# A change to a kernel

A Trainium2 kernel in raw Bass. Each change is traced through the code before it is run; then its result is given, and at the end why.

## The inputs

From the reference program:

~~~python
D_MODEL = 1024
BATCH = 1
SEQ = 512
DEPTH = 2
GRID_W = 64
CTX_LEN = 256
N_BRANCH = 4
BRANCH_W = D_MODEL // 2
GDN_HEADS = 4
GDN_DK = BRANCH_W // GDN_HEADS
GDN_DV = BRANCH_W // GDN_HEADS
GDN_CONV = 4
GDN_CHUNK = 64
HY_W = BRANCH_W
HY_ORDER = 2
HY_CONV = 3
HY_EMB = 33
HY_BANDS = (HY_EMB - 1) // 2
HY_FH = 64
HY_DECAY_TARGET = 1e-2
HY_FAST_PCT = 0.3
HY_SLOW_PCT = 1.5
HY_MIN_DECAY = math.log(HY_DECAY_TARGET) / HY_SLOW_PCT
HY_MAX_DECAY = math.log(HY_DECAY_TARGET) / HY_FAST_PCT
GQA_HEADS = 4
GQA_KV = 2
GQA_HD = BRANCH_W // GQA_HEADS
DIFF_HEADS = 4
DIFF_HD = BRANCH_W // DIFF_HEADS
DIFF_QK = DIFF_HD // 2
Q_BLOCK = 128
ROPE_THETA = 10000.0
EPS = 1e-6
ALPHA = (2.0 * DEPTH) ** 0.25
BETA = (8.0 * DEPTH) ** -0.25
N_IN = (3 * GDN_HEADS * GDN_DK + 4 * GDN_HEADS + BRANCH_W + 4 * HY_W + 2 * GQA_HEADS * GQA_HD + 2 * GQA_KV * GQA_HD
        + 4 * DIFF_HEADS * DIFF_QK + DIFF_HEADS * DIFF_HD + BRANCH_W + N_BRANCH * D_MODEL)
F32 = jnp.float32
~~~

The reference program's inputs, by name, type and shape:

~~~text
x: float32 [1, 512, 1024]
c: float32 [1, 1024]
ctx: float32 [1, 256, 1024]
c_ctx: float32 [1024]
w_ada: float32 [2, 1024, 3072]
b_ada: float32 [2, 3072]
w_in: float32 [2, 1024, 11792]
gdn_conv: float32 [2, 4, 1536]
gdn_a_log: float32 [2, 2, 4]
gdn_dt_bias: float32 [2, 2, 4]
gdn_norm: float32 [2, 128]
hy_conv: float32 [2, 3, 1536]
hy_w1: float32 [2, 33, 64]
hy_b1: float32 [2, 64]
hy_w2: float32 [2, 64, 64]
hy_b2: float32 [2, 64]
hy_w3: float32 [2, 64, 64]
hy_b3: float32 [2, 64]
hy_w4: float32 [2, 64, 2048]
hy_freq: float32 [2, 64]
hy_bias: float32 [2, 2, 512]
gqa_qn: float32 [2, 128]
gqa_kn: float32 [2, 128]
diff_lam: float32 [2, 4, 64]
diff_norm: float32 [2, 128]
w_br: float32 [2, 4, 512, 1024]
w_out: float32 [2, 1024, 1024]
ln_g: float32 [2, 1024]
ln_b: float32 [2, 1024]
~~~

## The kernel

This version passes the check below. Parts that the changes do not touch are left out, as marked.

~~~python
import math
from contextlib import ExitStack
import numpy as np
import concourse.bass as bass
from concourse import mybir
D = 1024
LAT, CTX = 512, 256
TOK = LAT + CTX
DEPTH = 2
BW = D // 2
HEADS, HD = 4, 128
KV = 2
# ... lines 13 to 17 left out
P = 128
KT = D // P
LT, CT = LAT // P, CTX // P
NT = LT + CT
# ... lines 22 to 34 left out
C_ID, C_LE, C_GT, C_GE, C_LT, C_ONE, C_SWAP, C_EPS = range(8)
# ... lines 36 to 270 left out
CLASS = 4
# ... lines 272 to 281 left out
        self.eng, self.sems = eng, sems
        self.made, self.due, self.pieces, self.owner = {}, {}, 0, {}
    def done(self, ins, name):
        ins.then_inc(self.sems[name], 1)
        self.made[name] = self.made.get(name, 0) + 1
    def own(self, name):
        self.eng.wait_ge(self.sems[name], self.made[name])
    def step(self, ins, name):
        self.done(ins, name)
        self.own(name)
    def take(self, name, n=1):
        self.due[name] = self.due.get(name, 0) + n
        self.eng.wait_ge(self.sems[name], self.due[name])
# ... lines 295 to 303 left out
def trunk(nc, A, out):
    es = ExitStack()
    with es:
        def sb(name, shape, dt=f32, stack=es):
            return stack.enter_context(nc.sbuf_tensor("t_" + name, shape, dt))
        names = ("stream_used", "w_hi", "w_ready", "fence_pe", "fence_act", "fence_dve", "act_step", "dve_step",
# ... lines 310 to 312 left out
                 "cv_tap", "cv_done", "cv_silu", "q_sq", "q_sum", "q_sum_ok", "kv_t", "kv_tok",
                 "k_sum", "k_sd", "k_norm", "k_t", "k_t_ok", "ab_w", "ab_ps", "ab_f", "ab_t", "ab_z", "ab_act", "ab_g",
                 "cum_ps", "cum_exp",
                 "g_gm", "g_d", "g_ed", "g_kk", "g_qk", "g_m", "g_a", "g_c", "g_x0",
                 "g_q", "g_q_ok", "g_p", "g_pt", "g_x", "g_y", "g_yf", "g_ktail", "g_ks", "g_r", "g_vn", "g_vn_ok", "g_pre",
                 "g_oi", "g_oa", "g_o1", "g_o2", "g_su", "g_s",
# ... lines 319 to 325 stand in the diff
                 "ld_c", "ld_const", "ld_filter", "ld_par", "ld_h", "ld_part", "ld_ftab", "st_h")
        sems = {n: es.enter_context(nc.semaphore(n)) for n in names}
        bada_ld = [es.enter_context(nc.semaphore(f"bada_ld{i}")) for i in range(2)]
        raw_ld = [es.enter_context(nc.semaphore(f"raw_ld{i}")) for i in range(RAW)]
        ht_ld = [es.enter_context(nc.semaphore(f"ht_ld{i}")) for i in range(3)]
# ... lines 331 to 335 left out
        ps = es.enter_context(nc.psum_tensor("ps", [P, 8, 512], f32))
# ... lines 337 to 348 left out
        def slot(i):
            return ps[:, 2 * i:2 * i + 2, :].rearrange("p a b -> p (a b)")
        with ExitStack() as m:
            early = sb("early", [P, KT * TOK], stack=m)
        u_hi = sb("u_hi", [P, KT, TOK], f32r)
        with ExitStack() as m:
# ... lines 355 to 362 left out
        with ExitStack() as m:
# ... lines 364 to 377 left out
        ident, ones, swap = cst[:, C_ID, :], cst[:, C_ONE, :], cst[:, C_SWAP, :]
        eps = cst[:, C_EPS, 0:1]
        eps128 = cst[:, C_EPS, 1:2]
        ident64 = cst[:, C_EPS, 64:P]
        near = slice(0, 64), slice(64, P)
# ... lines 383 to 391 left out
        m_buf = oT_flat[:, 0:2 * BW].rearrange("p (d w) -> p d w", d=2)
        g_gst = oT_flat[:, 2 * BW:4 * BW].rearrange("p (d w) -> p d w", d=2)
        ktail = oT_flat[:, 4 * BW:6 * BW].rearrange("p (d w) -> p d w", d=2)
        def from_row(t, d):
            return grp[:, d, 2, :] if t % 2 else m_buf[:, d, :]
        with ExitStack() as m:
            sd = sb("sd", [P, 2, 2, 4, BW], stack=m)
            sd_ctx = sb("sd_ctx", [P, 2, 2, 2, BW], stack=m)
# ... lines 400 to 409 left out
        dec = early[:, 0:NT * BW].rearrange("p (i w) -> p i w", i=NT)
        hyb = early[0:1, 3072:4096]
        row0 = early[0:1, 4096:4096 + BW]
        uf = oT_flat[:, 0:2 * TOK].rearrange("p (a t) -> p a t", a=2)
        with ExitStack() as m:
            qT, kT = sb("g_qT", [P, HEADS, TOK], stack=m), sb("g_kT", [P, HEADS, TOK], stack=m)
            gtok = sb("gtok", [P, NT, BW], stack=m)
            state = sb("state", [P, 2, BW], stack=m)
# ... lines 418 to 421 left out
            ssq = sb("ssq", [P, 4, NT * HEADS], stack=m)
            with ExitStack() as m2:
# ... lines 424 to 428 left out
            with ExitStack() as m2:
                grp = sb("grp", [P, 2, 7, BW], stack=m2)
        ktok = acc[:, 0:NT * BW].rearrange("p (i w) -> p i w", i=NT)
        vtok = acc[:, NT * BW:2 * NT * BW].rearrange("p (i w) -> p i w", i=NT)
        with ExitStack() as m:
            z = sb("z", [P, NT, BW], stack=m)
            y = sb("y", [P, 2, 4 * BW], stack=m)
            hring = sb("hring", [P, 2, 2, 2, BW], stack=m)
            hcv_all = sb("hcv", [P, 4 * BW], stack=m)
            h_odd = sb("h_odd", [P, 2, BW], stack=m)
            h_gst = sb("h_gst", [P, 2, BW], stack=m)
# ... lines 440 to 446 left out
        hw = oT[:, :, 0:LAT].rearrange("p (a b) t -> p a b t", a=2)
        with ExitStack() as m:
            aq = sb("aq", [P, HEADS, TOK], stack=m)
            ak = sb("ak", [P, HEADS, TOK], stack=m)
            av = sb("av", [P, NT, BW], stack=m)
            atok = sb("atok", [P, NT, BW], stack=m)
            tabs = sb("tabs", [P, 2, LAT], stack=m)
            prob = sb("prob", [P, 4, TOK], stack=m)
            pT = sb("pT", [P, 2, TOK], stack=m)
            asc = sb("asc", [P, 2, NT * HEADS], stack=m)
            amx = sb("amx", [P, 3, 8], stack=m)
            lamt = sb("lamt", [P, DQK], stack=m)
# ... lines 459 to 464 stand in the diff
            yv = sb("yv", [P, TOK], stack=m)
            sg = sb("sg", [P, KT, TOK], stack=m)
            sil_s = sb("sil_s", [P, max(SCAN_SILU), TOK], stack=m)
        with ExitStack() as m:
            mb_hi = sb("mb_hi", [P, KT - EARLY, TOK], f32r, m)
# ... lines 470 to 480 left out
        def segs(full):
            return ((0, LAT), (LAT, TOK)) if full else ((0, LAT),)
        def cuts(full):
            return ((0, 0, HALF), (1, HALF, TOK)) if full else ((0, 0, LAT),)
        def wide(i, full):
            return ps[:, 2 * i:2 * i + 2, 0:HALF] if full else ps[:, 2 * i, 0:LAT]
        def folded(x, full):
            return x.rearrange("p (a b) -> p a b", a=2) if full else x
        def tiles(full):
            return NT if full else LT
# ... lines 491 to 495 left out
        def tokens_of(x, base, nt, b):
            if nt == LT:
                return x[:, base + b:base + LAT:CLASS]
# ... lines 499 to 548 left out
        def items(l):
            return [(h, q) for h in range(HEADS) for q in range(tiles(l == 0))]
        def tile_at(l, diff, x):
            return x if diff else GQA_TILES[l][x]
        def value_slot(diff, x):
            return 2 + x % 2 if diff else 2
        def keys(q):
            return (0, TOK) if q < LT else (LAT, TOK)
        def by_head(x):
            return x.rearrange("p (h c) -> p h c", h=HEADS)
        def over_heads(m):
            return m.unsqueeze(1).broadcast_to([m.shape[0], HEADS, m.shape[1]])
        SCAN_PHASES = NT * 11
        def gate_units(l):
            return KT * len(segs(l == 0))
# ... lines 564 to 570 left out
        def scan_banks(l):
            n = len(segs(l == 0))
            return (6, 7) + (7,) * (n * (scan_tiles(l) - LAST_TILES - first_tiles(l))) + (6, 7) * n
        def first_tiles(l):
            return 2 // len(segs(l == 0))
# ... lines 576 to 579 left out
        def halves_by(l, p, phases, n):
            return 2 * p if p < 2 else 4 + (p - 2) * (2 * n * len(segs(l == 0)) - 4) // (phases - 4)
        block = es.enter_context(nc.Block())
        @block.sync
        def _(sp):
            at, spectra = [0], [0]
            def load(dst, src, name):
                sp.dma_start(dst, src).then_inc(sems[name], 16)
# ... lines 588 to 597 left out
            def class_table(dst, name):
                x = A["fwd"][0].rearrange("(q r) (c k f) -> q r c k f", r=CLASS, c=2, k=LT)
                for k in range(LT):
                    load(dst[32 * k:32 * k + 32, :, :, :], x[:, :, :, k, :], name)
            def parity_table(dst, name):
                x = A["fwd"][4][:, 0:2 * CTX].rearrange("p (c t f) -> p c t f", c=2, t=CT)
                y = dst.rearrange("p (r c f) -> p r c f", r=2, c=2)
# ... lines 605 to 637 left out
            def outputs(l):
                for i in range(tiles(l == 0)):
                    dst = A["h1"] if l == 0 else out
                    if l and i == LT - 1:
                        for n in range(2):
                            c = slice(512 * n, 512 * n + 512)
                            sp.wait_ge(sems["wo_end"], n + 1)
                            sp.dma_start(dst[P * i:P * i + P, c], acc_t[:, i, c]).then_inc(sems["st_h"], 16)
                        continue
                    sp.wait_ge(sems["wo_out"], (NT if l else 0) + i + 1)
                    sp.dma_start(dst[P * i:P * i + P, :], acc_t[:, i, :]).then_inc(sems["st_h"], 16)
# ... lines 649 to 789 left out
        def _(pool):
            for c, s in enumerate(CONV_AT):
# ... lines 792 to 796 left out
                hi, lo = conv_slot(c)
# ... lines 798 to 806 left out
        def _(pe):
            ln = Lane(pe, sems)
            at, nslot, spectra, freed, owner = [0], [0], [0], {}, {}
            def claim(*banks):
                for b in banks:
                    if b in owner:
                        name, n = owner.pop(b)
                        pe.wait_ge(sems[name], n)
            def lend(name, *banks):
                freed[name] = freed.get(name, 0) + 1
                for b in banks:
                    owner[b] = (name, freed[name])
# ... lines 819 to 827 left out
            def mm3(o, lh, ll, rh, rl, first, last):
                pe.matmul(o, lh, rh, start=first, stop=False)
                pe.matmul(o, lh, rl, start=False, stop=False)
                return pe.matmul(o, ll, rh, start=False, stop=last)
# ... lines 832 to 857 left out
            def project(full, reader, first=False):
# ... lines 859 to 861 left out
                hi, lo = piece()
# ... lines 863 to 870 left out
            def gate_steps(l, banks, n=WOVEN):
                x = 0
                for j in range(n):
                    hi, lo = piece()
# ... lines 875 to 1221 left out
            def out_norm(l, tok):
                ln.take("on_x", tiles(l == 0))
                for h in range(HEADS):
                    spread(lambda t: tok[:, t, h * P:(h + 1) * P], tiles(l == 0), 2 + h % 2, "on_t", "on_ok")
            def merge(l, n):
# ... lines 1227 to 1233 left out
                for p in range(4):
                    hi, lo = piece()
                    for dd in range(2):
                        i = 2 + dd
                        claim(2 * i, 2 * i + 1)
                        for k in range(BT):
                            for e, a, b in cuts(full):
                                c0 = (dd * BT + k) * P
                                last = mm3(ps[:, 2 * i + e, 0:b - a], hi[:, c0:c0 + P], lo[:, c0:c0 + P],
# ... lines 1243 to 1245 left out
            def hyena(l):
                full = l == 0
                def to_tok(o, j, conv, i=2):
# ... lines 1249 to 1252 left out
                    spread(lambda t: tokens_of(hcv[:, j % 2, :], 0, LT, t) if t < LT else
                           tokens_of(hcv[:, j % 2, :], LAT, CT, t - LT), tiles(full), i, "hy_tr", "hy_z")
                def forward(m):
                    for lo, name, reader in ((2, "f_fo", "hy_oc"), (0, "f_ev", "hy_ps")):
                        at = forward_at(0, m) + lo
                        claim(at, at + 1)
                        for r in range(lo, lo + 2):
                            for e in range(2):
                                last = pe.matmul(ps[:, at + r - lo, e * 256:e * 256 + 256], htab[:, r, e, :],
# ... lines 1262 to 1277 left out
                def inverse_ctx(i):
                    claim(6, 7)
                    for j in range(4):
                        for r in range(2):
                            for e in range(2):
                                y0 = (2 * r + e) * BW + j * P
# ... lines 1284 to 1339 left out
            def attend(l, diff):
                full = l == 0
                nqk = 8 if diff else 6
                def after(j):
                    if j >= nqk:
                        ln.take("at_vc")
                        spread(lambda t: pT[:, j % 2, t * P:(t + 1) * P], NT, value_slot(diff, j), "at_vt", "at_vtok")
                        return
                    if diff:
                        lend("at_qk")
# ... lines 1350 to 1369 stand in the diff
                        after(j - 1)
                its = items(l)
                nh = 2 if diff else 1
                def scores(n):
                    h, q = its[n]
                    ka, kb = keys(q)
                    for c in range(nh):
                        i = (n * nh + c) % 2
                        claim(2 * i, 2 * i + 1)
# ... lines 1379 to 1386 stand in the diff
                    nk = (keys(its[n][1])[1] - keys(its[n][1])[0]) // P
                    ln.take("at_norm")
                    claim(4, 5)
                    for t in range(nk):
                        last = pe.transpose(slot(2)[:, t * P:(t + 1) * P],
                                            prob[:, n * nh % (2 * nh), t * P:(t + 1) * P], ident)
                    ln.done(last, "at_pt")
                    lend("at_pt_ok", 4, 5)
                def weigh(n):
# ... lines 1396 to 1400 left out
                    for t in range(t0, NT):
                        p_t = pT[:, n % 2, (t - t0) * P:(t - t0 + 1) * P]
# ... lines 1403 to 1410 left out
                def main():
                    yield
                    after(nqk + (3 if diff else 1))
                    ln.take("at_qk", nqk)
                    ln.take("at_vtok", 4 if diff else 2)
# ... lines 1416 to 1428 left out
            def project_out(l):
                full, kept = l == 0, []
                for kind, a, b in projecting(l):
# ... lines 1432 to 1440 left out
                    if kind == "out":
# ... lines 1442 to 1444 left out
                        hi, lo = piece()
                        kept.append((hi, lo))
                        for x, i in enumerate(halves(l)[h]):
# ... lines 1448 to 1450 left out
                            for kk in range(2):
                                k = 2 * b + kk
                                last = mm3(ps[:, bank, :], *mixed(k, slice(i * P, (i + 1) * P)),
                                           hi[:, kk * 512:(kk + 1) * 512], lo[:, kk * 512:(kk + 1) * 512],
                                           k == 0, k == KT - 1)
                        ln.done(last, "stream_used")
                    if kind == "held":
                        bank = out_bank(l, 1, b, a - 2)
                        claim(bank)
                        for k in range(KT):
                            hi, lo = kept[4 * b + k // 2]
                            c = slice(k % 2 * 512, k % 2 * 512 + 512)
                            last = mm3(ps[:, bank, :], *mixed(k, slice(a * P, (a + 1) * P)), hi[:, c], lo[:, c],
# ... lines 1464 to 1470 left out
            for l in range(DEPTH):
# ... lines 1472 to 1490 left out
                out_norm(l, atok)
# ... lines 1492 to 1496 left out
        def _(act):
# ... lines 1498 to 1519 left out
            def gate_evacs(l, banks, stage, n=WOVEN):
                x = 0
                for j in range(n):
                    for _, a, b in cuts(l == 0):
# ... lines 1524 to 1526 left out
                        whole = x % len(segs(l == 0)) == 0
# ... lines 1528 to 1562 left out
            def run(o, i, f, **kw):
                return act.activation(o, i, f, **kw)
            def width(full):
                return TOK if full else LAT
# ... lines 1567 to 1578 left out
            def open_layer(l):
# ... lines 1580 to 1585 left out
                for kind, a, b in opening(l):
                    if kind == "net":
                        sine(l, a)
                        if a == 0 and l == 0:
                            for dst, src in filter_inputs(l):
                                act.dma_start(dst, src).then_inc(sems["ld_filter"], 16)
                        if a == 1 and l == 0:
                            for dst, src in context_decays():
                                act.dma_start(dst, src).then_inc(sems["ld_par"], 16)
                            for i in range(FIRST_TILES):
                                act.dma_start(acc_t[:, i, :], residual(l, i)).then_inc(sems["ld_h"], 16)
                        if a == 2 and l == 0:
                            act.dma_start(cst[:, 1:8, :], A["cst"][:, 1:8, :]).then_inc(sems["ld_c"], 16)
                            for dst, src in latent_decays():
                                act.dma_start(dst, src).then_inc(sems["ld_h"], 16)
# ... lines 1601 to 1647 left out
                    if kind == "u":
# ... lines 1649 to 1652 left out
                        for r, (c, d) in enumerate(segs(True)):
                            last = run(uf[:, a % 2, c:d], slot(u_slot(l, a))[:, c:d], ACT.Identity,
                                       scale=mod[:, 8 + a, r:r + 1], bias=mod[:, a, r:r + 1])
# ... lines 1656 to 1659 left out
            def gdn_project(l, evacs):
                def tok(j):
                    if j < 4:
                        return
                    h, dst = j % 4, ktok if j < 8 else vtok
# ... lines 1665 to 1667 left out
                for j in range(12):
# ... lines 1669 to 1671 left out
                    ln.done(run(folded(gcv[:, j % 2, 0:w], full), next_wide(full), ACT.Copy,
                                scale=par[:, 4 * j + 1:4 * j + 2]), "cv_tap")
# ... lines 1674 to 1777 left out
            def out_norm(l, ss, w, evacs, staged):
                n = HEADS * tiles(l == 0)
                for _ in segs(l == 0):
                    next(evacs)
                ln.take("on_ss")
                ln.done(run(ss[:, 1, 0:n], ss[:, 0, 0:n], ACT.Sqrt, scale=1.0 / HD, bias=eps), "on_sd")
                for _ in evacs:
                    last = "the tiles behind the last round"
                for h in range(HEADS):
# ... lines 1787 to 1790 left out
                    ln.done(run(oT[:, h, 0:width(l == 0)], slot(2 + h % 2)[:, 0:width(l == 0)], ACT.Copy, scale=w),
                            "on_ok")
            def merge(l, n):
                w = width(l == 0)
# ... lines 1795 to 1811 left out
            def conv_tap(l, ftile, j, last=False):
                w = width(l == 0)
# ... lines 1814 to 1819 left out
                ln.done(run(folded(hcv[:, j % 2, 0:w], l == 0), s, ACT.Copy, scale=par[:, c:c + 1]), "cv_tap")
            def hyena(l):
                w = width(l == 0)
                def tok(j, i=2):
                    nt = tiles(l == 0)
                    ln.take("hy_tr")
                    ln.done(run(z[:, 0:nt, j * P:(j + 1) * P],
                                slot(i)[:, 0:w].rearrange("p (t c) -> p t c", t=nt), ACT.Copy), "hy_z")
                def results(st, j):
                    t0, nt, parts = (LT, CT, 2) if st else (0, LT, CLASS)
                    o0 = inverse_at(st, j)
                    ln.done(run(oT[:, j, t0 * P:(t0 + nt) * P].rearrange("p (s r) -> p r s", r=parts),
                                ps_flat[:, o0:o0 + nt * P].rearrange("p (r s) -> p r s", r=parts), ACT.Copy), "hy_inv")
# ... lines 1833 to 1841 left out
                for o in range(2):
                    for j in range(2, 4):
# ... lines 1844 to 1849 left out
                        if j == 2 and o == 0:
                            act.wait_ge(sems["ld_ftab"], 16 * (23 if l else 14))
                            ln.done(run(hinv[:, :, :, :],
                                        y[:, 1, 0:2 * LAT].rearrange("p (e s r) -> p e r s", e=2, r=CLASS), ACT.Copy),
# ... lines 1854 to 1886 left out
            def attend(l, diff):
                nqk, nv = (8, 4) if diff else (6, 2)
                def late(j):
                    if j >= nqk:
                        v = j - nqk
                        ln.take("at_vt")
                        ln.done(run(av[:, :, v * P:(v + 1) * P],
                                    slot(value_slot(diff, j))[:, 0:TOK].rearrange("p (t c) -> p t c", t=NT), ACT.Copy),
# ... lines 1895 to 1903 stand in the diff
                    ln.own("at_xw")
                    act.wait_ge(sems["at_qk"], qk0 + j)
                    for r in range(2):
                        act.dma_start(prob[r:P:2, 2 + j % 2, 0:LAT], pT[1 - r:P:2, j % 2, 0:LAT])\
                            .then_inc(sems["at_sw"], 16)
                qk0 = ln.due.get("at_qk", 0)
                for j in range(nqk + nv):
                    full = l == 0 or tile_at(l, diff, j) >= 4
                    w = width(full)
                    pieces_used()
                    s = next_wide(full)
                    moved = folded(pT[:, j % 2, 0:w], full)
                    if j >= 2:
                        if j - 2 < nqk:
                            act.wait_ge(sems["at_qk"], qk0 + j - 1)
                        else:
                            act.wait_ge(sems["at_vt"], ln.due.get("at_vt", 0))
                    if j >= nqk:
                        ln.done(run(moved, s, ACT.Copy), "at_vc")
                    elif diff:
                        ln.done(run(moved, s, ACT.Copy, scale=DQK ** -0.5 if j < 4 else 1.0), "at_xw")
                    else:
                        c = PAR_QN if tile_at(l, diff, j) < 4 else PAR_KN
                        ln.done(run(moved, s, ACT.Copy, scale=par[:, c:c + 1]), "at_xw")
                        ln.done(run(folded(prob[:, j % 2, 0:w], full), s, ACT.Square), "at_sq")
                    if j:
                        late(j - 1)
                    if j < nqk:
                        neighbours(j)
                    if diff and j == 0:
                        ln.take("at_ssq")
# ... lines 1935 to 1940 stand in the diff
                its = items(l)
                nh = 2 if diff else 1
                def exps(n):
                    h, q = its[n]
                    nk = keys(q)[1] - keys(q)[0]
                    if n >= 2:
                        act.wait_ge(sems["at_pt"], pt0 + n - 1)
                    for c in range(nh):
                        i = n * nh + c
                        ln.take("at_max")
                        sc = 1.0 if diff else asc[:, 1, q * HEADS + h:q * HEADS + h + 1]
                        ln.done(run(prob[:, i % (2 * nh), 0:nk], slot(i % 2)[:, 0:nk], ACT.Exp, scale=sc,
                                    bias=amx[:, 0, 4 + i % 4:5 + i % 4], accum_out=amx[:, 1, i % 4:i % 4 + 1]), "at_exp")
                def put(n):
# ... lines 1955 to 1958 left out
                    ln.done(run(pT[:, n % 2, 0:nk], slot(2)[:, 0:nk], ACT.Copy), "at_pt_ok")
                pt0, pv0 = ln.due.get("at_pt", 0), ln.due.get("at_pv", 0)
                def main():
                    yield
                    late(nqk + nv - 1)
# ... lines 1964 to 1974 left out
                evacs = gate_evacs(l, (7,), a_gst)
# ... lines 1976 to 1978 left out
            def project_out(l):
                full = l == 0
                for k in range(EARLY, 0 if full else KT):
                    act.wait_ge(sems["mg_acc"], KT * (4 * DEPTH - 1) + k + 1)
                    ln.done(run(mixed(k, slice(0, LAT))[0], acc_f[:, k, 0:LAT], ACT.Copy), "wo_x")
# ... lines 1984 to 1996 left out
            for l in range(DEPTH):
# ... lines 1998 to 2016 left out
                out_norm(l, ass, lam[:, 6:7], evacs, False)
# ... lines 2018 to 2022 left out
        def _(dve):
# ... lines 2024 to 2028 left out
            def width(full):
                return TOK if full else LAT
            def tt(o, a, b, op):
                return dve.tensor_tensor(o, a, b, op)
# ... lines 2033 to 2038 left out
            def step(ins):
                ln.step(ins, "dve_step")
            def split(x, hi, lo, name):
                step(dve.tensor_copy(hi, x))
                ln.done(tt(lo, x, hi.bitcast(f32), ALU.subtract), name)
# ... lines 2044 to 2048 left out
            def reduced(l, at_slot):
                w = width(l == 0)
# ... lines 2051 to 2054 left out
                step(ts(a, slot(at_slot)[0:m, 0:w], par[0:m, PAR_B + i:PAR_B + i + 1], par[0:m, PAR_FR:PAR_FR + 1],
                        ALU.add, ALU.mult))
                step(ts(k, a, 1.0 / (2 * math.pi), MAGIC, ALU.mult, ALU.add))
                step(ts(k, k, MAGIC, None, ALU.subtract))
# ... lines 2059 to 2061 left out
            def row(l, n):
                dve.wait_ge(bada_ld[n % 2], 16 * (3 * l + n // 2 + 1))
                dst = mrow[:, n % 2, :] if n < 4 else grow[:, (n - 4) * 512:(n - 3) * 512]
                ln.done(tt(dst, ps[0:2, 6 + n % 2, :], bada[:, n % 2, :], ALU.add), "ada_row")
# ... lines 2066 to 2072 left out
            def unit_factors(v, r, i, n):
                ln.take("ln_sd")
                step(dve.reciprocal(r[:, i:i + 1], r[:, i:i + 1]))
# ... lines 2076 to 2098 left out
            def ended(i):
# ... lines 2100 to 2104 left out
                parts = 2 if i == LT - 1 else 1
# ... lines 2106 to 2191 left out
            def shifted(full, x):
                for a, b in segs(full):
                    for e, c, d in cuts(full):
                        lo, hi = max(c, a, a + x), min(d, b, b + x)
# ... lines 2196 to 2206 left out
            def gdn_project(l):
# ... lines 2208 to 2211 left out
                def late(j):
                    if j < 4:
                        ln.take("q_sum")
                        t = tiles(full)
                        dst = ssq[:, 0, :].rearrange("p (t h) -> p t h", h=HEADS)[:, 0:t, j]
# ... lines 2217 to 2419 left out
            def out_norm(l, tok, ss, tmp, rq=None):
                nt = tiles(l == 0)
                n = slice(0, nt * HEADS)
                for i in range(nt):
                    step(tt(tmp, tok[:, i, :], tok[:, i, :], ALU.mult))
                    ins = dve.tensor_reduce(ss[:, 0, i * HEADS:(i + 1) * HEADS], by_head(tmp), AX.X, ALU.add)
# ... lines 2426 to 2433 left out
                step(dve.reciprocal(ss[:, 1, n], ss[:, 1, n]))
                if rq is not None:
                    step(tt(ss[:, 1, n], ss[:, 1, n], rq[:, n], ALU.mult))
                for i in range(nt):
                    x = by_head(tok[:, i, :])
                    r = ss[:, 1, i * HEADS:(i + 1) * HEADS].unsqueeze(2).broadcast_to([P, HEADS, P])
                    ln.done(tt(x, x, r, ALU.mult), "on_x")
            def merge(l, first, last=False):
                w = width(l == 0)
                ahead = silu_ahead(l, 0 if first else 1)
                for j in range(BT):
# ... lines 2445 to 2451 left out
                    ln.step(tt(b_lo[:, j, 0:w], yv[:, 0:w], b_hi[:, j, 0:w].bitcast(f32), ALU.subtract), "mg_y")
                ln.skip(1)
                nslot[0] += 1
                for p in range(4):
                    ln.take("mg_sg", 2)
                    for dd in range(2):
# ... lines 2458 to 2465 left out
                        else:
                            step(tt(folded(yv[:, 0:w], full), s, gate, ALU.mult))
                            ln.step(tt(acc_f[:, k, 0:w], acc_f[:, k, 0:w], yv[:, 0:w], ALU.add), "mg_acc")
                            if last and k < EARLY:
                                split(acc_f[:, k, 0:w], *mixed(k, slice(0, w)), "wo_in")
            def hyena(l):
                full = l == 0
                w = width(full)
                def low(at):
# ... lines 2475 to 2479 left out
                    tt(wlo[:, c % CONV, :], raw[:, CONV_AT[c] % RAW, :], whi[:, c % CONV, :].bitcast(f32),
                       ALU.subtract).then_inc(sems["w_ready"], 1)
                def apart(i, turned, x):
# ... lines 2483 to 2487 left out
                    ln.step(tt(two[:, 1, :, :], ps[:, x:x + 2, :], h_odd[:, :, :], ALU.subtract), "hy_ps")
                    dve.wait_ge(sems["hy_tr"], turned)
                    tt(hv8[:, 0:3:2, :], t[:, 0:5:4, :], t[:, 2:8:5, :], ALU.add)
                    tt(hv8[:, 1:4:2, :], t[:, 0:5:4, :], t[:, 2:8:5, :], ALU.subtract)
                    tt(hv8[:, 4:8:3, :], t[:, 1:6:4, :], t[:, 3:7:3, :], ALU.add)
                    step(tt(hv8[:, 5:7, :], t[:, 1:6:4, :], t[:, 3:7:3, :], ALU.subtract))
                def together(i):
                    o = y[:, i % 2, :].rearrange("p (g w) -> p g w", g=8)
                    tt(hv8[:, 0:4, :], oT[:, :, 0:256], oT[:, :, 256:512], ALU.add)
                    tt(hv8[:, 4:8:3, :], oT[:, 0:2, 0:256], oT[:, 0:2, 256:512], ALU.subtract)
                    step(tt(hv8[:, 5:7, :], oT[:, 2:4, 0:256], oT[:, 2:4, 256:512], ALU.subtract))
                    tt(o[:, 0:2, :], hv8[:, 0:4:2, :], hv8[:, 1:4:2, :], ALU.add)
                    tt(o[:, 2:4, :], hv8[:, 0:4:2, :], hv8[:, 1:4:2, :], ALU.subtract)
                    tt(o[:, 4:6, :], hv8[:, 4:6, :], hv8[:, 6:8, :], ALU.add)
                    ln.step(tt(o[:, 6:8, :], hv8[:, 4:6, :], hv8[:, 6:8, :], ALU.subtract), "hy_y")
# ... lines 2503 to 2505 left out
                for o in range(2):
# ... lines 2507 to 2516 left out
                    for kind, st, m in convolution(l, o):
# ... lines 2518 to 2525 left out
                        if st:
                            tt(hv[:, :, 0, :], ps[:, 0:2, :], h_odd[:, :, :], ALU.add)
                            ln.step(tt(hv[:, :, 1, :], ps[:, 0:2, :], h_odd[:, :, :], ALU.subtract), "hy_ps")
# ... lines 2529 to 2536 left out
                        step(tt(hw[:, 0, :, :], hw[:, 0, :, :], hw[:, 1, :, :], ALU.subtract))
# ... lines 2538 to 2541 left out
                        if st:
# ... lines 2543 to 2546 left out
                            ln.step(tt(yv2[:, 1, :, :], hw[:, :, 0, :], hw[:, :, 1, :], ALU.subtract), "hy_y")
# ... lines 2548 to 2553 left out
                    for j in range(2):
                        dst = oT[:, j, 0:w] if o else hcv[:, j, 0:w]
                        ln.done(tt(dst, hcv[:, j, 0:w], oT[:, j, 0:w], ALU.mult), "hy_z1")
                    ln.take("hy_inv", 2)
                for j in range(2, 4):
                    ln.piece()
                    cv = hcv[:, j % 2, :]
                    conv(next_index(), cv, full, 3, PAR_HC + 3 * (4 + j), "cv_done")
                    ln.done(tt(oT[:, j, 0:w], cv[:, 0:w], oT[:, j, 0:w], ALU.mult), "hy_z1")
# ... lines 2563 to 2569 stand in the diff
                step(ts(sin, sin, lam[:, 7:8], -1.0, ALU.mult, ALU.mult))
                if diff:
                    lp = par[:, PAR_LAM:PAR_LAM + 4 * DQK].rearrange("p (i c) -> p i c", i=4)
                    for i in range(2):
                        step(tt(lamt[:, :], lp[:, 2 * i, :], lp[:, 2 * i + 1, :], ALU.mult))
                        ln.step(dve.tensor_reduce(lam[:, i:i + 1], lamt[:, :], AX.X, ALU.add),
# ... lines 2576 to 2588 stand in the diff
                    ln.take("at_sw", 32)
                    step(tt(tmp, prob[:, 2 + j % 2, 0:LAT], sin, ALU.mult))
                    if diff:
# ... lines 2592 to 2598 stand in the diff
                        ln.done(dve.tensor_copy(a, ps[:, 7, 0:t]), "at_qk")
# ... lines 2600 to 2608 stand in the diff
                    ln.take("at_ssd")
                    lam_init = 0.8 - 0.6 * math.exp(-0.3 * l)
                    step(tt(lam[:, 4:5], lam[:, 3:4], lam[:, 2:3], ALU.subtract))
                    step(ts(lam[:, 5:6], lam[:, 4:5], lam_init, None, ALU.subtract))
                    step(ts(lam[:, 6:7], par[:, PAR_DN:PAR_DN + 1], 1.0 - lam_init, None, ALU.mult))
                else:
                    ln.own("at_qk")
                    ln.done(dve.tensor_copy(amx[:, 0, 0:1], asc[:, 0, 0:1]), "at_ssq")
                    ln.take("at_ssd")
                    step(dve.reciprocal(asc[:, 1, :], asc[:, 1, :]))
                    ln.step(ts(asc[:, 1, :], asc[:, 1, :], HD ** -0.5, None, ALU.mult), "at_sc")
                its = items(l)
                nh = 2 if diff else 1
                def maxima(n):
                    h, q = its[n]
                    nk = keys(q)[1] - keys(q)[0]
                    for c in range(nh):
                        i = n * nh + c
                        ln.take("at_s")
                        bias = amx[:, 0, 4 + i % 4:5 + i % 4]
                        if diff:
                            ln.done(dve.reduce_max(bias, slot(i % 2)[:, 0:nk], AX.X, negate=True), "at_max")
                            continue
                        mx = amx[:, 0, i % 4:i % 4 + 1]
                        step(dve.reduce_max(mx, slot(i % 2)[:, 0:nk], AX.X))
                        sc = asc[:, 1, q * HEADS + h:q * HEADS + h + 1]
                        ln.done(ts(bias, mx, sc, -1.0, ALU.mult, ALU.mult), "at_max")
                def inverse_sums(n):
                    return amx[:, 2, 2 * n % 8:2 * n % 8 + 2]
                def normalise(n):
# ... lines 2639 to 2641 left out
                    p0 = prob[:, i % (2 * nh), 0:nk]
                    ln.take("at_exp", nh)
                    if diff:
                        r, sums = inverse_sums(n), amx[:, 1, i % 4:i % 4 + 2]
                        p1 = prob[:, i % 4 + 1, 0:nk]
                        step(dve.reciprocal(r, sums))
# ... lines 2648 to 2651 left out
                    step(dve.reciprocal(r, amx[:, 1, i % 4:i % 4 + 1]))
                    ln.done(ts(p0, p0, r, None, ALU.mult), "at_norm")
                def results(n):
                    h, q = its[n]
                    ln.take("at_pv")
                    if diff:
                        dst = atok[:, q, h * P:(h + 1) * P]
                        ln.done(ts(dst, ps[:, 6, 0:P], inverse_sums(n)[:, 0:1], None, ALU.mult), "at_o")
# ... lines 2660 to 2671 left out
            def project_out(l):
                full = l == 0
                w = width(full)
                for k in range(EARLY, KT):
                    if full:
                        split(acc_f[:, k, 0:w], *mixed(k, slice(0, w)), "wo_in")
                        continue
                    ln.take("wo_x")
                    hi, lo = mixed(k, slice(0, w))
                    ln.done(tt(lo, acc_f[:, k, 0:w], hi.bitcast(f32), ALU.subtract), "wo_in")
# ... lines 2682 to 2714 left out
            for l in range(DEPTH):
# ... lines 2716 to 2732 left out
                out_norm(l, atok, ass, prob[:, 0, 0:BW])
# ... lines 2734 to 2737 left out
def shape_tables():
# ... lines 2739 to 2749 left out
    cst[:, C_EPS, 1] = EPS * HD
# ... lines 2751 to 2771 left out
    lo, hi = math.log(1e-2) / 1.5, math.log(1e-2) / 0.3
# ... lines 2773 to 2826 left out
def kernel(**inputs):
# ... lines 2828 to 2832 left out
    A = {k: nc.dram_tensor("in_" + k, v.shape, mybir.dt.from_np(v.dtype), kind="ExternalInput").ap()
         for k, v in arrays.items()}
    A["h1"] = nc.dram_tensor("h1", (TOK, D), f32, kind="Internal").ap()
    A["hs"] = nc.dram_tensor("hs", (DEPTH, 2, 2, 4, P, 2, BW), f32, kind="Internal").ap()
# ... lines 2837 to 2840 left out
~~~

## The check

Each version is built for the chip and then run in the instruction-level simulator with its race detector on. The run must end, and the outputs must be finite and agree with the reference within bounds. A version can fail by a data race, a semaphore race, a deadlock, NaN or inf, wrong values, a read of memory that it has not written, or a refusal by the build. The simulator fills memory that was never written with NaN and refuses most reads of bytes that still belong to an earlier tile.

## Change 1, to the kernel above

~~~diff
--- before.py
+++ after.py
@@ -319,7 +319,7 @@
                  "on_ss", "on_sd", "on_x", "on_t", "on_ok",
                  "mg_sil", "mg_y", "mg_sg", "mg_br", "mg_acc", "gl_mm", "gl_ev",
                  "hy_z1", "hy_tr", "hy_z", "hy_oc", "hy_ps", "hy_h", "hy_y", "hy_iv", "hy_inv",
-                 "at_xw", "at_sq", "at_sw", "at_sum", "at_rs", "at_qk", "at_vc", "at_vt", "at_vtok",
+                 "at_xw", "at_sq", "at_sw", "at_sum", "at_rs", "at_dg", "at_rk", "at_kn", "at_qk", "at_vc", "at_vt", "at_vtok",
                  "at_ssq", "at_ssd", "at_sc",
                  "at_s", "at_max", "at_exp", "at_norm", "at_pt", "at_pt_ok", "at_pv", "at_o",
                  "wo_in", "wo_gb", "wo_gb_ok", "wo_t", "wo_h", "wo_x", "wo_g", "wo_out", "wo_end",
@@ -459,6 +459,13 @@
             lam = sb("lam", [P, 8], stack=m)
             ass = sb("ass", [P, 3, NT * HEADS], stack=m)
             a_gst = sb("a_gst", [P, 2, BW], stack=m)
+        diag = a_gst[:, :, :].rearrange("p a b -> p (a b)")[:, 0:TOK]
+        with ExitStack() as m:
+            aq_lo = sb("aq_lo", [P, HEADS, TOK], f32r, m)
+            ak_lo = sb("ak_lo", [P, KV, TOK], f32r, m)
+            ak_hi = sb("ak_hi", [P, KV, TOK], f32r, m)
+            sb("pad_av", [P, NT, BW], stack=m)
+            aq_hi = sb("aq_hi", [P, HEADS, TOK], f32r, m)
         with ExitStack() as m:
             b_hi, b_lo = sb("b_hi", [P, BT, TOK], f32r, m), sb("b_lo", [P, BT, TOK], f32r, m)
             sil = sb("sil", [P, 2, TOK], stack=m)
@@ -1350,20 +1357,25 @@
                         return
                     lend("at_xw")
                     ln.take("at_sq")
-                    if tile_at(l, diff, j) < 4:
-                        claim(7)
-                        for t in range(tiles(full)):
-                            last = pe.matmul(ps[:, 7, t:t + 1], prob[:, j % 2, t * P:(t + 1) * P], ones[:, 0:1],
-                                             start=True, stop=True)
-                        ln.done(last, "at_sum")
+                    key = tile_at(l, diff, j) >= 4
+                    claim(7)
+                    for t in range(tiles(full or key)):
+                        last = pe.matmul(ps[:, 7, t:t + 1], prob[:, j % 2, t * P:(t + 1) * P], ones[:, 0:1],
+                                         start=True, stop=True)
+                    ln.done(last, "at_sum")
+                    if key:
+                        lend("at_qk")
+                        lend("at_rs", 7)
+                    else:
                         lend("at_qk", 7)
-                    else:
+                    if j and tile_at(l, diff, j - 1) >= 4:
+                        ln.take("at_dg")
                         claim(4, 5)
-                        for a, b in segs(True):
-                            last = pe.matmul(slot(2)[:, a:b], ones, prob[:, j % 2, a:b], start=True, stop=True)
-                        ln.done(last, "at_sum")
-                        lend("at_qk")
-                        lend("at_rs", 4, 5)
+                        for t in range(NT):
+                            c = slice(t * P, (t + 1) * P)
+                            last = pe.matmul(slot(2)[:, c], ones, diag[:, c], start=True, stop=True)
+                        ln.done(last, "at_rk")
+                        lend("at_kn", 4, 5)
                 for j in range(nqk + (4 if diff else 2)):
                     project(full or tile_at(l, diff, j) >= 4, "at_vc" if j >= nqk else "at_xw" if diff else "at_sq")
                     if j:
@@ -1379,8 +1391,13 @@
                         r = slice(64 * c, 64 * c + 64) if diff else slice(0, P)
                         for a in range(ka, kb, 512):
                             b = min(a + 512, kb)
-                            last = pe.matmul(slot(i)[:, a - ka:b - ka], aq[r, h, q * P:(q + 1) * P],
-                                             ak[r, h if diff else h // 2, a:b], start=True, stop=True)
+                            if diff:
+                                last = pe.matmul(slot(i)[:, a - ka:b - ka], aq[r, h, q * P:(q + 1) * P],
+                                                 ak[r, h, a:b], start=True, stop=True)
+                            else:
+                                last = mm3(slot(i)[:, a - ka:b - ka], aq_hi[:, h, q * P:(q + 1) * P],
+                                           aq_lo[:, h, q * P:(q + 1) * P], ak_hi[:, h // 2, a:b],
+                                           ak_lo[:, h // 2, a:b], True, True)
                         ln.done(last, "at_s")
                         lend("at_exp", 2 * i, 2 * i + 1)
                 def turn_probs(n):
@@ -1895,9 +1912,8 @@
                                 "at_vtok")
                     elif not diff and tile_at(l, diff, j) >= 4:
                         ln.take("at_sum")
-                        act.wait_ge(sems["at_qk"], qk0 + j)
-                        ln.done(run(atok[:, 1:3, :].rearrange("p a b -> p (a b)")[:, 0:TOK], slot(2)[:, 0:TOK],
-                                    ACT.Sqrt, scale=1.0 / HD, bias=eps), "at_rs")
+                        ln.done(run(ass[:, tile_at(l, diff, j) - 4, 0:NT], ps[:, 7, 0:NT], ACT.Sqrt, scale=1.0 / HD,
+                                    bias=eps), "at_rs")
                     elif not diff:
                         ln.due["at_sum"] = ln.due.get("at_sum", 0) + 1
                 def neighbours(j):
@@ -1935,6 +1951,7 @@
                         ln.done(run(lam[:, 2:4], lam[:, 0:2], ACT.Exp), "at_ssd")
                 ln.due["at_qk"] = qk0 + nqk
                 if not diff:
+                    act.wait_ge(sems["at_qk"], qk0 + nqk)
                     ln.take("at_ssq")
                     ln.done(run(asc[:, 1, :], asc[:, 0, :], ACT.Sqrt, scale=1.0 / HD, bias=eps), "at_ssd")
                     run(lam[:, 2:3], eps, ACT.Exp)
@@ -2563,7 +2580,6 @@
             def attend(l, diff):
                 full = l == 0
                 nqk, nv = (8, 4) if diff else (6, 2)
-                rs = atok[:, 1:3, :].rearrange("p a b -> p (a b)")[:, 0:TOK]
                 dve.wait_ge(sems["ld_part"], 16 * (4 * l + (3 if diff else 2)))
                 cos, sin = tabs[:, 0, :], tabs[:, 1, :]
                 step(dve.tensor_reduce(lam[:, 7:8], swap, AX.X, ALU.add))
@@ -2576,13 +2592,23 @@
                                 "at_ssq" if i else "dve_step")
                 else:
                     step(dve.memset(asc[:, 0, :], 1.0))
+                def parts(x, hi, lo):
+                    step(dve.tensor_copy(hi, x))
+                    return tt(lo, x, hi.bitcast(f32), ALU.subtract)
+                def finished_key(j):
+                    k = tile_at(l, diff, j) - 4
+                    dst, xw, rk = ak[:, k, :], pT[:, j % 2, :], slot(2)
+                    ln.take("at_rk")
+                    tt(dst[:, LAT:TOK], xw[:, LAT:TOK], rk[:, LAT:TOK], ALU.mult)
+                    ln.step(tt(dst[:, 0:LAT], dst[:, 0:LAT], rk[:, 0:LAT], ALU.mult), "at_kn")
+                    ln.step(parts(dst, ak_hi[:, k, :], ak_lo[:, k, :]), "at_qk")
                 for j in range(nqk):
                     x = tile_at(l, diff, j)
                     dst = (aq if x < 4 else ak)[:, x % 4, :]
                     wide = full or x >= 4
                     ln.take("at_xw")
                     xw = pT[:, j % 2, :]
-                    tmp = atok[:, 0, :]
+                    tmp = atok[:, 0, :] if diff else prob[:, 2 + j % 2, 0:LAT]
                     tt(dst[:, 0:LAT], xw[:, 0:LAT], cos, ALU.mult)
                     if wide and (diff or x < 4):
                         dve.tensor_copy(dst[:, LAT:TOK], xw[:, LAT:TOK])
@@ -2592,7 +2618,11 @@
                         ln.step(tt(dst[:, 0:LAT], dst[:, 0:LAT], tmp, ALU.add), "at_qk")
                         continue
                     step(tt(dst[:, 0:LAT], dst[:, 0:LAT], tmp, ALU.add))
+                    if j and tile_at(l, diff, j - 1) >= 4:
+                        finished_key(j - 1)
                     if x < 4:
+                        w = width(full)
+                        step(parts(dst[:, 0:w], aq_hi[:, x, 0:w], aq_lo[:, x, 0:w]))
                         ln.take("at_sum")
                         t = tiles(full)
                         a = asc[:, 0, :].rearrange("p (t h) -> p t h", h=HEADS)[:, 0:t, x]
@@ -2600,9 +2630,10 @@
                     else:
                         ln.due["at_sum"] = ln.due.get("at_sum", 0) + 1
                         ln.take("at_rs")
-                        step(dve.reciprocal(rs, rs))
-                        tt(dst[:, LAT:TOK], xw[:, LAT:TOK], rs[:, LAT:TOK], ALU.mult)
-                        ln.step(tt(dst[:, 0:LAT], dst[:, 0:LAT], rs[:, 0:LAT], ALU.mult), "at_qk")
+                        r = ass[:, x - 4, 0:NT]
+                        step(dve.reciprocal(r, r))
+                        ln.done(tt(diag.rearrange("p (t c) -> p t c", t=NT), ident.unsqueeze(1).broadcast_to([P, NT, P]),
+                                   r.unsqueeze(2).broadcast_to([P, NT, P]), ALU.mult), "at_dg")
                 ln.skip(nqk + nv + WOVEN)
                 nslot[0] += nqk + nv
                 if diff:
~~~

### Trace

1. The diff, hunk by hunk.
   - Names: adds semaphores `at_dg`, `at_rk`, `at_kn`.
   - Buffers: `diag` is a view of `a_gst`. `aq_lo`, `ak_lo`, `ak_hi`, `pad_av`, `aq_hi` go in a new stack group beside the group of `aq`, `ak`, `av`, `atok`.
   - PE `after`: every tile sums its squares into bank 7. After the tile that follows a key, PE takes `at_dg`, builds ones × diag in banks 4 and 5, increments `at_rk` and lends them under `at_kn`.
   - PE `scores`: GQA uses `mm3` on the hi/lo parts.
   - ACT `late`: the key's Sqrt reads `ps[:, 7, 0:NT]` into `ass`, and its `at_qk` wait is gone.
   - ACT after the loop: a wait for `qk0 + nqk` is added.
   - DVE: the `rs` view goes; `parts` and `finished_key` are added; `tmp` moves to `prob[:, 2 + j % 2]` for GQA; queries are split; a key's trip now ends with `at_dg`, and its `at_qk` increment moves to the next trip.

2. Buffers. `aq` is 4·768·4 = 12288 bytes, and so is each of `ak`, `av`, `atok`. If both groups start at one address, `aq_lo` lies on `aq`, `ak_lo` (6144) on `ak[:, 0:2]`, `ak_hi` on `ak[:, 2:4]`, `pad_av` on `av`, and `aq_hi` on `atok`. The new group totals 49152 bytes, less than the old group with `tabs` and `prob` added, so space does not grow.

3. Is `parts` safe when `lo` lies on `x`? `step(dve.tensor_copy(hi, x))` waits for `hi`, then `tt(lo, x, hi...)` writes the element positions it reads, in both the query and key layouts. It is elementwise on identical patterns. For keys `hi` is in slots 2 and 3, and x % 4 is only 0 or 1, so nothing live is covered. `aq_hi` on `atok` explains the move of `tmp`.

4. Could GQA's `results` overwrite `aq_hi` through `atok`? The GQA destination is in lines left out, so this stays undecided.

5. Operand legality. `diag` is a [P, NT, P] product of `ident` and the reciprocals, both in SBUF. `tt(..., xw, rk)` has one PSUM input, within VectorE's limit of one tensor input from PSUM. Each `slot(2)[:, c]` output is 128 columns: t = 0..3 in bank 4, t = 4, 5 in bank 5, none crossing. The column sums write `ps[:, 7, t:t+1]` with `start=True` and nothing accumulates later on them, so clearing the bank's bits loses no partial sum.

6. Bank 7. After a key PE does `lend("at_rs", 7)`, and the next `claim(7)` waits for ACT's Sqrt. After a query it does `lend("at_qk", 7)`, and DVE's copy of bank 7 carries `at_qk`. The order of `at_qk` increments matches tile order: a key at j increments in trip j+1 through `finished_key(j - 1)`, ahead of that trip's own query increment. So the totals are right if the loop can run.

7. Who waits on `at_qk` while a key is pending? Three places on ACT, besides waits on PE such as the `claim(7)` after a query.
   - `if j - 2 < nqk: act.wait_ge(sems["at_qk"], qk0 + j - 1)`: needs tiles 0..j-2 done.
   - `neighbours(j)`: `act.wait_ge(sems["at_qk"], qk0 + j)`: needs tiles 0..j-1 done.
   - the added wait after the loop.

   The hunk around `def neighbours(j):` leaves the second one unchanged.

8. Run with a key at k. Take k = 2 as an example, with qk0 = 0; the actual order in `GQA_TILES` is left out.
   - DVE trips 0 and 1 are queries, so `at_qk` = 2.
   - ACT trip 2: the move waits for `at_qk` ≥ 1, `neighbours(2)` waits for ≥ 2, and both pass. The two DMAs give `at_sw` 32 more, 96 in total.
   - DVE trip 2 (key): takes `at_xw` and `at_sw` up to 96, forms the rotation, takes `at_rs`, takes the reciprocal, writes `diag`, increments `at_dg`. `at_qk` is still 2.
   - ACT trip 3: the move waits for `at_qk` ≥ 2 and passes. The copy increments `at_xw` and the square `at_sq`. `late(2)` takes `at_sum` and increments `at_rs`. Then `neighbours(3)` waits for `at_qk` ≥ 3.
   - DVE trip 3: takes `at_xw`, computes `xw * cos`, then reaches `ln.take("at_sw", 32)`, which wants 128.

9. Who raises `at_qk` to 3? Only `ln.step(parts(dst, ak_hi[:, k, :], ak_lo[:, k, :]), "at_qk")` in `finished_key(2)`. That call stands in DVE trip 3 after `ln.take("at_sw", 32)` and after the step that adds `tmp`. Who raises `at_sw` from 96 to 128? Only the two `act.dma_start(prob[r:P:2, 2 + j % 2, 0:LAT], ...)` of `neighbours(3)`, which stand behind ACT's wait for `at_qk` ≥ 3. Each holds the other.

10. Can another route break the cycle? PE's `after(3)` can take `at_sq` and `at_dg` and issue `at_rk`, but DVE is blocked before `take("at_rk")`. PE never increments `at_qk`. ACT is an in-order stream, so its DMAs cannot pass the wait. In the old code the key's own trip ended with `ln.step(..., "at_qk")`, which is why the same wait used to be met.

11. Does the tile order matter? If the key is at j = 0, `neighbours(1)` waits for 1 with `at_qk` at 0. With two consecutive keys, the trip after the first still calls `finished_key` only past its `at_sw` take. If the key is last (j = 5), the loop ends without `finished_key(5)`, and the added wait for `qk0 + nqk` stays one short. Every placement stops. Layer 0 with `diff` false always has tiles x ≥ 4, since `ak` must be filled.

12. Could something fail earlier? `tmp` in `prob[:, 2 + j % 2]` is overwritten by the DMA of `neighbours(j + 2)` only after `at_qk` ≥ qk0 + j + 2, so it is ordered. `diag` over `a_gst` and `aq_hi` over `atok` have earlier users in lines left out. No printed line makes either a race before the first key.

13. Weighing: the stop in steps 8 to 10 is certain on any schedule, in the first GQA attention. The possible `atok` overlap would only arise in the score loop, which is never reached. The forecast is a deadlock between ACT in `neighbours` waiting on `at_qk` and DVE waiting on `at_sw`.

Verdict before the run: it deadlocks (chance of passing: 3 in 100).

### Result

The version deadlocked.

~~~text
DeadlockException: Deadlock detected!
simulate(): machine quiescent with 19 timeline(s) still parked — deadlock:
  core 0 I-1201: parked on SemWait { wait: SyncWait { sync_type: semaphore, id: 101, ant_name: Some("w_hi"), wait_mode: sem_ge_imm, wait_value: Some(62), wait_reg: None }, receive_overhead_ns: 35 }
  core 0 I-21266: parked on SemWait { wait: SyncWait { sync_type: semaphore, id: 208, ant_name: Some("at_qk"), wait_mode: sem_ge_imm, wait_value: Some(1), wait_reg: None }, receive_overhead_ns: 4 }
  core 0 I-25412: parked on SemWait { wait: SyncWait { sync_type: semaphore, id: 202, ant_name: Some("at_sw"), wait_mode: sem_ge_imm, wait_value: Some(64), wait_reg: None }, receive_overhead_ns: 7 }
[cut]
~~~

## Trying a fix

Steps 7 to 11 already found this fault, and step 11's case with the key at j = 0 fits the numbers: ACT's `neighbours(1)` wants `at_qk` ≥ 1, and DVE's trip 1 wants `at_sw` ≥ 64. The message is cut; its `w_hi` line likely waits behind them.

~~~diff
--- before.py
+++ after.py
@@ -1919,5 +1919,8 @@
                 def neighbours(j):
                     ln.own("at_xw")
-                    act.wait_ge(sems["at_qk"], qk0 + j)
+                    if not diff and j and tile_at(l, diff, j - 1) >= 4:
+                        ln.take("at_dg")
+                    else:
+                        act.wait_ge(sems["at_qk"], qk0 + j)
                     for r in range(2):
                         act.dma_start(prob[r:P:2, 2 + j % 2, 0:LAT], pT[1 - r:P:2, j % 2, 0:LAT])\
~~~

A key's `at_dg` follows its `at_sw` take in the same DVE trip, and its `at_rs` comes from `late(j - 1)`, ahead of `neighbours(j)`, so the cycle opens. The next DMAs still follow that take, which keeps `at_sw` free of a semaphore race, and the move's wait protects `prob`. A key in last place would still stop. Earlier users of `a_gst`, `ass` and `atok` in left-out lines could race; that is the main risk, and passing is more likely than not. Chance of passing: 72 in 100.

The patched version passed the check.

The patched version passed, so the cycle is gone in the simulator; it was not run on a chip. The patch cures the fault and keeps the whole change. A key in last place would still get neither PE's products with `diag` nor DVE's `finished_key` call, since both stand in the trip of the next query or key tile. The risks named for `a_gst`, `ass` and `atok` rested on left-out lines; no race was reported.

## Why change 1 failed

The rule comes from the code and the message: a wait must not stand ahead, on its own engine, of what its increment needs. Before the change the key's own trip ended with the increment, so the wait in `neighbours` could be met. That wait also kept a later tile's DMAs behind DVE's take for the tile before. As long as the DMAs of both tiles increment the one semaphore `at_sw` and DVE's take for a tile counts only the DMAs up to that tile's own, a repair has to keep that order, or else put those DMAs behind the completion of the DMAs that the take counted. A chip would be harmed too, since these are real semaphore waits; the Trainium skill's "Debugging Trainium Hangs" lists an unsatisfiable set of waits as a cause of hangs.

The trace in hindsight. The forecast was right. Steps 8 to 10 decided it, with a key at 2 as a stand-in because the order in `GQA_TILES` is left out; step 11's case with the key at j = 0 is the one reported.

One case in step 11 is incomplete: with a key last, the added wait is indeed one short, but ACT would stop before it, at the move of j = 7, which waits for qk0 + 6 (not run). The patched version met neither stop in its run.

Steps 4 and 12 left the overlap of `aq_hi` with `atok` and of `diag` with `a_gst` open on left-out lines. The failing run does not settle them; the patched version, which keeps both, passed the race detector.

To carry over. When a change postpones an increment to a later loop trip, list every wait on that semaphore and check that none stands ahead of an action, here a DMA, that the postponed increment now needs.
